# One hybrid transformer step with two attention mixes, gating and squared-ReLU MLP

A Trainium2 kernel in Tile, and a series of changes to it. Each change is traced through the code, then its result is given.

The kernel lists most streamed weight tiles as steps in `wsteps`; `run()` walks the list, issuing loads ahead, preparing weights ahead, running the step's matmuls and then the work registered in `cal`. Each fp32 operand of a weight step is split into a high and a low part, and TensorE adds three products per tile into PSUM, mostly in banks of `pacc`, while `paux` serves transposes and short sums. The MLP alternates up projections with down projections of the previous piece; `up_pair` computes two up units together with seven products, in seven banks plus `Z`. The 4 KiB SBUF tiles share the 48 slots of tag "g", and a slot is freed once all accessors of its tile are done. Semaphores come from the tracked accesses, and `tc.manual_schedule()` keeps each engine's instructions in code order.

## The inputs

The reference program's inputs, by name, type and shape:

~~~text
x_prompt: float32 [1, 128, 2048]
x_sample: float32 [1, 128, 2048]
cache_a_k: float32 [1, 1, 128, 2, 128]
cache_a_v: float32 [1, 1, 128, 2, 128]
cache_b_k: float32 [1, 1, 128, 8, 128]
cache_b_v: float32 [1, 1, 128, 8, 128]
c: float32 [1, 2048]
c_ctx: float32 [2048]
norm1_w: float32 [1, 2048]
norm2_w: float32 [1, 2048]
w_ada: float32 [1, 2048, 12288]
b_ada: float32 [1, 12288]
w_in: float32 [1, 2048, 8704]
q_norm_a: float32 [1, 128]
k_norm_a: float32 [1, 128]
q_norm_b: float32 [1, 128]
k_norm_b: float32 [1, 128]
sink_a: float32 [1, 8]
rpb_b: float32 [1, 8, 15, 31]
w_br_a: float32 [1, 1024, 2048]
w_br_b: float32 [1, 1024, 2048]
w_out: float32 [1, 2048, 2048]
w_up: float32 [1, 2048, 8192]
w_down: float32 [1, 8192, 2048]
~~~

## The kernel

This version passes the check below. Parts that the changes do not touch are left out, as marked.

~~~python
from contextlib import ExitStack
import numpy as np
import concourse.bass as bass
import concourse.tile as tile
from concourse import mybir
from concourse._compat import with_exitstack
from concourse.masks import make_identity
F32 = mybir.dt.float32
F32R = mybir.dt.float32r
BF16 = mybir.dt.bfloat16
AF = mybir.ActivationFunctionType
OP = mybir.AluOpType
AX = mybir.AxisListType
P = 128
D = 2048
KC = D // P
HD = 128
NH = 8
GRID_W = 64
NA_COLS = 16
DFF = 8192
EPS = 1e-6
NEG = -1e30
SCALE = HD ** -0.5
GEN = 48
JOB_GAP = 5
JOB_AT = (0, 1, 3, 6, 8)
POST_AT = {("kvA", 0): -3, ("qA", 0): 0, ("qA", 1): 3, ("kB", 0): 6, ("qB", 0): 9, ("kB", 1): 13, ("qB", 1): 17}
LA = 4
T_AT = (4, 4)
PREP_IN = (4, 6)
LA_OUT = {3: 3, 4: 2, 5: 2, 6: 2, 7: 2, 8: 2}
RL = 4
SS_AT = (56,60,64,68,136,140,146,150)
FB_DVE = 8
DOT_RATE = ((44, 0.5), (52, 1.15), (72, 0.6), (88, 1.4), (112, 1.0), (120, 1.45), (152, 0.95), (168, 1.1))
DOT_G2 = 0, 3.2
DOT_IN = [*range(0, 10), *range(20, 30)]
PIECES = [[2 * i, 2 * i + 1] for i in range(8)]
PLACES = {4: (0, 2, 5, 7), 5: (0, 2, 4, 6, 7), 6: (0, 1, 3, 5, 6, 7), 7: (0, 1, 2, 3, 5, 6, 7), 8: range(8)}
FAST = {p: PLACES[n] for p, n in zip(range(1, 8), (4, 4, 4, 4, 4, 4, 4))}
NFAST, T_PAIR = 4, (10, 12)
LA_MLP, RL_MLP = 3, 3
LA_S = {5: 6, 4: 5, 3: 4, 2: 5, 1: 4}
CHUNKS = [2, 2, 2, 4, 6]
ADA_AT = [None, 3, 11, 18, 23, 29, 34, 39]
XS_AT = {1: 6, 2: 15, 3: 26}
COL = {"qA": 0, "kvA": 1024, "qB": 1536, "kB": 2560, "vB": 3584, "gA": 4608, "gB": 6656}
@with_exitstack
def tile_hybrid_step(ctx: ExitStack, tc: tile.TileContext, a):
    nc = tc.nc
    ctx.enter_context(tc.manual_schedule())
    cp = ctx.enter_context(tc.tile_pool(name="consts", bufs=1))
    gp = ctx.enter_context(tc.tile_pool(name="gen", bufs=GEN))
    sp = ctx.enter_context(tc.tile_pool(name="small", bufs=6))
    pacc = ctx.enter_context(tc.tile_pool(name="pacc", bufs=4, space=bass.MemoryType.PSUM))
    paux = ctx.enter_context(tc.tile_pool(name="paux", bufs=4, space=bass.MemoryType.PSUM))
    act, dve, pe, pool, sync = nc.scalar, nc.vector, nc.tensor, nc.gpsimd, nc.sync
    def G(name, dt=F32):
        return gp.tile([P, 1024], dt, name=name, tag="g")
    def SM(n, name):
        return sp.tile([P, 32], F32, name=name, tag="s", bufs=14)[:, :n]
    def bank(name, pool_=None):
        return (pool_ or paux).tile([P, 512], F32, name=name, tag="b")
    def copy(out, in_):
        act.activation(out, in_, AF.Copy)
    def split(hi, lo, full):
        copy(hi, full)
        dve.tensor_tensor(lo, full, hi.bitcast(F32), op=OP.subtract)
    cols = cp.tile([P, 164], F32, name="cols")
    act.dma_start(cols, a["cols"])
    xnT = [G(f"xnT{g}").rearrange("p (k s t) -> p k s t", k=4, s=2) for g in range(4)]
    for g in range(4):
        sync.dma_start(xnT[g].rearrange("p k s t -> p (k s t)"), a["xT"][g])
    baT = cols[:, 32:128].rearrange("p (a k) -> p a k", k=KC)
    nwT = cols[:, 128:160].rearrange("p (a k) -> p a k", k=KC)
    qkw = cols[:, 160:164]
    wm = G("wm", BF16)[:, 0:512]
    dve.memset(wm, 0.0)
    ps_warm = bank("ps_warm", pacc)
    def warm(n):
        for _ in range(n):
            pe.matmul(ps_warm, wm[:, 0:P], wm, start=True, stop=True)
    onef = cp.tile([P, P], F32, name="onef")
    dve.memset(onef, 1.0)
    pw = cp.tile([P, 64], F32, name="pw")
    pool.memset(pw, -0.5)
    cpad = cp.tile([P, KC, 32], F32, name="cpad")
    pool.memset(cpad, 0.0)
    ident = cp.tile([P, P], F32, name="ident")
    make_identity(nc, ident)
    inv = cp.tile([P, 1], F32, name="inv")
# ... lines 93 to 95 left out
    def rsqrt(out, in_, add):
        n = in_.shape[-1]
        t = SM(n, "rs")
        pool.tensor_scalar(t, in_, add, None, op0=OP.add)
        pool.tensor_tensor(out, t, pw[:, :n], op=OP.pow)
# ... lines 101 to 120 left out
    rt = cp.tile([P, 512], F32, name="rt")
    rD, rB = rt[:, 0:256].rearrange("p (s t) -> p s t", s=2), rt[:, 256:512]
    def stat_tok():
        ss = sp.tile([P, 512], F32, name="ss", tag="S", bufs=2)[:, 0:256]
        copy(ss, ps_ss[:, 0:256])
        for s in range(2):
            pe.matmul(ps_ss[:, 256 + s:257 + s], ss[:, s * P:s * P + P], inv, start=True, stop=True)
        dve.tensor_scalar(r, ps_ss[:, 256:258], EPS, None, op0=OP.add)
        pool.tensor_tensor(r, r, pw[:, 0:2], op=OP.pow)
        for s in range(2):
            dve.tensor_scalar(rD[:, s, :], ident, r[:, s:s + 1], None, op0=OP.mult)
    def stat_all():
        ps_r = bank("ps_r")[:, 0:256]
        pe.matmul(ps_r, onef, rD.rearrange("p s t -> p (s t)"), start=True, stop=True)
        copy(rB, ps_r)
    def x_scale(g, k0=0, k1=4):
        v = xnT[g][:, k0:k1].rearrange("p k s t -> p k (s t)")
        dve.tensor_tensor(v, v, rB.unsqueeze(1).to_broadcast([P, k1 - k0, 256]), op=OP.mult)
    def wsrc(w, k0, c0):
        return w[k0 // 2, c0 // 512]
    wsteps = []
    cal = {}
    def at(i, fn):
        cal.setdefault(i, []).append(fn)
    pre = {}
    loads = []
    def load_at(i, fn):
        loads.append((i, len(loads), fn))
    def add_step(src, mm, key, half=0):
        st = {"half": half, "mm": mm, "key": key, "i": len(wsteps)}
        wsteps.append(st)
        def load():
            st["raw"] = G("raw")
            sync.dma_start(st["raw"], src)
        load_at(st["i"] - LA, load)
    def add_w(w, k0, c0, mm, key):
        for half in range(2):
            add_step(wsrc(w, k0 + 2 * half, c0), mm, key, half)
    def prep_hi(st):
        st["hi"] = G("wH", F32R)
        copy(st["hi"], st["raw"])
    def prep_lo(st, k):
        if k == 0:
            st["lo"] = G("wL", F32R)
        c = slice(512 * k, 512 * k + 512)
        dve.tensor_tensor(st["lo"][:, c], st["raw"][:, c], st["hi"].bitcast(F32)[:, c], op=OP.subtract)
    def prep(st):
        if "prep" in st:
            st.pop("prep")()
            return
        if "hi" not in st:
            prep_hi(st)
        if "lo" not in st:
            st["lo"] = G("wL", F32R)
            dve.tensor_tensor(st["lo"], st["raw"], st["hi"].bitcast(F32), op=OP.subtract)
        st.pop("raw")
        st["hl"] = tuple(st.pop(n).rearrange("p (k n) -> p k n", k=2) for n in ("hi", "lo"))
    prep_next = [0]
    def prep_to(end):
        while prep_next[0] < min(len(wsteps), end):
            prep(wsteps[prep_next[0]])
            prep_next[0] += 1
    la_at, rl_at = {}, {}
    def run():
        loads.sort(key=lambda x: x[:2])
        for st in wsteps:
            while loads and loads[0][0] <= st["i"] + rl_at.get(st["i"], RL):
                loads.pop(0)[2]()
            for j in sorted(j for j in pre if j <= st["i"]):
                for fn in pre.pop(j):
                    fn()
            prep_to(st["i"] + la_at.get(st["i"], LA) + 1)
            st["mm"](st)
            st["hl"] = None
            st["mm"] = None
            for fn in cal.pop(st["i"], []):
                fn()
    def mm3(acc, stat, st, first, last, order=(0, 1)):
        wh, wl = st["hl"]
        for k in range(2):
            kk = 2 * st["half"] + k
            for tb in order:
                sh, sl = stat(kk, tb)
                f, l = first and k == 0, last and k == 1
                pe.matmul(acc[tb], sh, wh[:, k, :], start=f, stop=False)
                pe.matmul(acc[tb], sh, wl[:, k, :], start=False, stop=False)
                pe.matmul(acc[tb], sl, wh[:, k, :], start=False, stop=l)
    def pair_load(box, nsub, fb):
        for q in range(4):
            box[fb, q] = G("araw")
            sync.dma_start(box[fb, q], a["w_pair"][nsub, fb][:, 1024 * q:1024 * q + 1024])
    def pair_mm_q(box, j, fb, q):
        if j == 0 and q == 0:
            box["ps"] = bank("ps_ada")
        raw = box.pop((fb, q)).rearrange("p (k n) -> p k n", k=4)
        for k in range(4):
            pe.matmul(box["ps"][32 * k:32 * k + 32, 256 * j:256 * j + 256], cpad[:, 4 * q + k, :], raw[:, k, :],
                      start=j == 0 and q == 0, stop=j == 1 and q == 3, tile_position=(0, 32 * k))
    def pair_mm(box, j, fb):
        for q in range(4):
            pair_mm_q(box, j, fb, q)
    def ada_evac(box, n=512):
        box["S"] = sp.tile([P, 512], F32, name="S", tag="S", bufs=2)
        copy(box["S"][:, 0:n], box.pop("ps")[:, 0:n])
    mod = {}
    def ada_cols(box, nsub, k0, nk):
        shT, scT = mod[nsub]
        ps = bank("ps_sel")
        for i in range(2 * nk):
            pe.transpose(ps[:, i * P:(i + 1) * P], box["S"][:, i * P:(i + 1) * P], ident)
        ks = slice(k0, k0 + nk)
        t = SM(4 * nk, "t")
        dve.tensor_reduce(t.rearrange("p (i m) -> p i m", m=2),
                          ps[:, 0:2 * nk * P].rearrange("p (i j m) -> p i m j", j=4, m=32)[:, :, 0:2, :],
                          axis=AX.X, op=OP.add)
        tv = t.rearrange("p (k w s) -> p w k s", w=2, s=2)
        for w, dst in ((1, scT), (0, shT)):
            b = baT[:, 3 * nsub + w, ks].unsqueeze(2).to_broadcast([P, nk, 2])
            dve.tensor_tensor(dst[:, ks, :], tv[:, w], b, op=OP.add)
        dve.scalar_tensor_tensor(scT[:, ks, :], scT[:, ks, :], 1.0,
                                 nwT[:, nsub, ks].unsqueeze(2).to_broadcast([P, nk, 2]), op0=OP.add, op1=OP.mult)
    for n in range(2):
        mod[n] = (cp.tile([P, KC, 2], F32, name=f"shT{n}"), cp.tile([P, KC, 2], F32, name=f"scT{n}"))
# ... lines 244 to 256 left out
    def split_h(k0, nk):
        g, ks = k0 // 4, slice(k0 % 4, k0 % 4 + nk)
        split(hH[g][:, ks], hL[g][:, ks], xnT[g][:, ks])
    def h_stat(g):
        return lambda kk, tb: (hH[g][:, kk, tb, :], hL[g][:, kk, tb, :])
# ... lines 262 to 266 left out
    def start_steps(u, k0, nk):
        box = {}
        def mm(st, kt):
            if kt == 0:
                box["acc"] = [bank("acc", pacc) for _ in range(2)]
            acc = box["acc"]
            wh, wl = st["hl"]
            last = kt + 2 == nk
            for k in range(2):
                g, kg = divmod(k0 + kt + k, 4)
                for tb in range(2):
                    sh, sl = hH[g][:, kg, tb, :], hL[g][:, kg, tb, :]
                    pe.matmul(acc[tb], sh, wh[:, k, :], start=kt == 0 and k == 0, stop=False)
                    pe.matmul(acc[tb], sh, wl[:, k, :], start=False, stop=False)
                    pe.matmul(acc[tb], sl, wh[:, k, :], start=False, stop=last and k == 1)
            if not last:
                return
            if k0 == 0:
                units[u] = G(f"u_{u[0]}{u[1]}").rearrange("p (s n) -> p s n", s=2)
            for tb in range(2):
                if k0 == 0:
                    copy(units[u][:, tb, :], acc[tb])
                else:
                    dve.tensor_tensor(units[u][:, tb, :], units[u][:, tb, :], acc[tb], op=OP.add)
            box.clear()
        for kt in range(0, nk, 2):
            add_step(wsrc(w_in, k0 + kt, COL[u[0]] + 512 * u[1]), lambda st, kt=kt: mm(st, kt), u)
    def pre_at(i, fn):
        pre.setdefault(i, []).append(fn)
# ... lines 296 to 322 left out
    for nk in CHUNKS:
        for u in first_units:
            start_steps(u, k0, nk)
        k0 += nk
    def unit(w, c0, ktiles, stat, evac, key, order="both"):
        box = {}
        n = len(ktiles)
        for j, k0 in enumerate(ktiles):
            def mm(st, j=j):
                if j == 0 and st["half"] == 0:
                    box["acc"] = [bank("acc", pacc) for _ in range(2)]
                mm3(box["acc"], stat(j), st, j == 0 and st["half"] == 0, j == n - 1 and st["half"] == 1)
                if j == n - 1 and st["half"] == 1:
                    evac(box["acc"])
            add_w(w, k0, c0, mm, key)
    def unit_raw(u):
        def evac(acc):
            units[u] = G(f"u_{u[0]}{u[1]}").rearrange("p (s n) -> p s n", s=2)
            for tb in range(2):
                copy(units[u][:, tb, :], acc[tb])
        return evac
# ... lines 344 to 347 left out
    def unit_gate(u):
        def evac(acc):
            gates[u] = G(f"g_{u[0]}{u[1]}").rearrange("p (s n) -> p s n", s=2)
            for tb in range(2):
                act.activation(gates[u][:, tb, :], acc[tb], AF.Sigmoid if u in direct else AF.Copy)
        return evac
    direct = {("gA", 2), ("gA", 3)}
    for u in [("gB", n) for n in range(4)] + [("gA", n) for n in range(4)]:
        unit(w_in, COL[u[0]] + 512 * u[1], [0, 4, 8, 12], h_stat, unit_gate(u), u)
    def end_of(key):
        return max(st["i"] for st in wsteps if st["key"] == key)
    K2 = {}
    def load_consts():
        rc = G("rope")[:, 0:256].rearrange("p (a b c) -> p a b c", a=2, b=4)
        sync.dma_start(rc.rearrange("p a b c -> p (a b c)"), a["rope"])
        wb = cp.tile([P, 3, HD], F32, name="wb")
# ... lines 364 to 375 left out
        sk = cp.tile([P, 2, NH], F32, name="sink")
# ... lines 377 to 402 left out
    T = {}
# ... lines 404 to 451 left out
    def v_out(u):
        pool.dma_start(a["new_b_v"][0, 0, :, 4 * u[1]:4 * u[1] + 4, :].rearrange("t h d -> t (h d)"), units[u][:, 0, :])
# ... lines 454 to 468 left out
        def kT(h, b):
            if mix == "A":
                return T["kvA", 0][:, s, g, :] if b == 0 else K2["kTcA"][:, g, :]
            return T["kB", g][:, s, h, :] if b == 0 else K2["kTcB"][:, 4 * g + h, :]
        def v(h, b):
            if mix == "A":
                return units["kvA", 0][:, s, 256 + g * P:256 + (g + 1) * P] if b == 0 else K2["ca"][:, 1, g, :]
            return units["vB", g][:, s, h * P:(h + 1) * P] if b == 0 else K2["cbv"][:, 4 * g + h, :]
# ... lines 477 to 553 left out
    def sigmoids():
        for u in gates:
            if u not in direct:
                t = gates[u].rearrange("p s n -> p (s n)")
                act.activation(t, t, AF.Sigmoid)
# ... lines 559 to 563 left out
    def tT(src, hi, lo):
        for s in range(2):
            ps = bank("ps_T")
            for k in range(4):
                pe.transpose(ps[:, k * P:(k + 1) * P], src[:, s, k * P:(k + 1) * P], ident)
            psv = ps.rearrange("p (k t) -> p k t", k=4)
            copy(hi[:, :, s, :], psv)
            dve.tensor_tensor(lo[:, :, s, :], psv, hi[:, :, s, :].bitcast(F32), op=OP.subtract)
    def HL(name):
        return [G(name + x, F32R).rearrange("p (k s t) -> p k s t", k=4, s=2) for x in "HL"]
    def br_unit(n):
        def evac_a(acc):
            for s in range(2):
                dve.tensor_tensor(gates["gA", n][:, s, :], gates["gA", n][:, s, :], acc[s], op=OP.mult)
# ... lines 578 to 584 left out
        def stat(mix):
            return lambda j: (lambda kk, tb: (oH[mix, j][:, kk, tb, :], oL[mix, j][:, kk, tb, :]))
        unit(a["w_br_a"], 512 * n, [0, 4], stat("A"), evac_a, ("ya", n))
        unit(a["w_br_b"], 512 * n, [0, 4], stat("B"), evac_b, ("yb", n))
        def trans():
            mH[n], mL[n] = HL(f"m{n}")
            tT(mt.pop(n), mH[n], mL[n])
# ... lines 592 to 598 left out
    def load_x(n):
        x1[n] = G(f"x1_{n}").rearrange("p (s n) -> p s n", s=2)
        for s in range(2):
            sync.dma_start(x1[n][:, s, :], xin[s][:, n * 512:(n + 1) * 512])
    ssq2 = cp.tile([P, 2, 4], F32, name="ssq2")
    def resid(which, acc, n, s):
        t = sp.tile([P, 512], F32, name="t", tag="S", bufs=2)
        dve.tensor_tensor(t, gbc[which, n][:, s, :], acc, op=OP.mult)
        dve.tensor_tensor(x1[n][:, s, :], x1[n][:, s, :], t, op=OP.add)
    def square_sum(n, s):
        t = sp.tile([P, 512], F32, name="t", tag="S", bufs=2)
        act.activation(t, x1[n][:, s, :], AF.Square, accum_out=ssq2[:, s, n:n + 1])
    def m_stat(j):
        return lambda kk, tb: (mH[j][:, kk, tb, :], mL[j][:, kk, tb, :])
# ... lines 613 to 615 left out
    def out_unit(n):
        def evac(acc):
            for s in range(2):
                resid("g1", acc[s], n, s)
                square_sum(n, s)
        unit(a["w_out"], 512 * n, [0, 4, 8, 12], m_stat, evac, ("out", n))
    def split_unit(w, c0, stat, evac_s, key, mid):
        box = {"hl": []}
        tiles = [{} for _ in range(4)]
# ... lines 625 to 636 left out
        for j in range(4):
            def mm(st, j=j):
                jj = 2 * j + st["half"]
                if jj == 0:
                    box["acc"] = [bank("acc", pacc) for _ in range(2)]
                box["hl"].append(st["hl"])
                stt = st["hl"]
                for k in range(2):
                    kk = 2 * st["half"] + k
                    sh, sl = stat(j)(kk, 0)
                    pe.matmul(box["acc"][0], sh, stt[0][:, k, :], start=jj == 0 and k == 0, stop=False)
                    pe.matmul(box["acc"][0], sh, stt[1][:, k, :], start=False, stop=False)
                    pe.matmul(box["acc"][0], sl, stt[0][:, k, :], start=False, stop=jj == 7 and k == 1)
                for fn in mid.get((0, jj), []):
                    fn()
                if jj == 7:
                    evac_s(box["acc"][0], 0)
                    pass_s(1, {i: mid.get((1, i), []) for i in range(8)})
                    box.clear()
# ... lines 656 to 659 left out
    def norm2(s):
# ... lines 661 to 665 left out
        for n in range(4):
            if n not in h2f:
                h2f[n] = G(f"h2f{n}").rearrange("p (s n) -> p s n", s=2)
            if n % 2:
                act.activation(h2f[n][:, s, :], x1[n][:, s, :], AF.Copy, scale=r)
            else:
                dve.tensor_scalar(h2f[n][:, s, :], x1[n][:, s, :], r, None, op0=OP.mult)
    def norm2_T(s, g):
        shT, scT = mod[1]
        if g not in h2H:
            h2H[g], h2L[g] = HL(f"h2{g}")
        ps = bank("ps_h2")
# ... lines 678 to 680 left out
        for k in range(4):
            kk = 4 * g + k
            if g % 2:
                dve.tensor_scalar(full[:, k, :], ps[:, k * P:(k + 1) * P], scT[:, kk, s:s + 1], shT[:, kk, s:s + 1],
                                  op0=OP.mult, op1=OP.add)
            else:
                act.activation(full[:, k, :], ps[:, k * P:(k + 1) * P], AF.Identity,
                               scale=scT[:, kk, s:s + 1], bias=shT[:, kk, s:s + 1])
    def norm2_split(s, g):
        split(h2H[g][:, :, s, :], h2L[g][:, :, s, :], h2f[g][:, s, :].rearrange("p (k t) -> p k t", k=4))
    def norm2_at(p, s):
        T, S = (lambda g: lambda: norm2_T(s, g)), (lambda g: lambda: norm2_split(s, g))
        j = T_AT[s]
        return {(p, j): [T(0), T(1), S(0)], (p, j + 1): [T(2), T(3), S(1)], (p, j + 2): [S(2), S(3)]}
    def evac_out3(acc, s):
        resid("g1", acc, 3, s)
        square_sum(3, s)
        norm2(s)
    split_unit(a["w_out"], 512 * 3, m_stat, evac_out3, ("out", 3), norm2_at(1, 0))
    aH, aL = {}, {}
    up_r = {}
    def h2_stat(j):
        return lambda kk, tb: (h2H[j][:, kk, tb, :], h2L[j][:, kk, tb, :])
    def up_evac(n, acc, s):
        if n not in up_r:
            up_r[n] = G(f"up{n}").rearrange("p (s n) -> p s n", s=2)
        act.activation(up_r[n][:, s, :], acc, AF.Relu)
        act.activation(up_r[n][:, s, :], up_r[n][:, s, :], AF.Square)
    dp = ctx.enter_context(tc.tile_pool(name="dram", bufs=1, space=bass.MemoryType.DRAM))
    x1d = {}
    def x1_away(n):
        x1d[n] = dp.tile([P, 1024], F32, name=f"x1d{n}")
        sync.dma_start(x1d[n], x1.pop(n).rearrange("p s n -> p (s n)"))
    def x1_back(n):
        t = G(f"x1b_{n}")
        sync.dma_start(t, x1d[n])
        x1[n] = t.rearrange("p (s n) -> p s n", s=2)
    def up_T(n):
        aH[n], aL[n] = HL(f"a{n}")
        tT(up_r.pop(n), aH[n], aL[n])
    def up_unit(n):
        w, c0 = a["w_up"], 512 * n
        if n == 0:
            split_unit(w, c0, h2_stat, lambda acc, s: up_evac(0, acc, s), ("up", 0), norm2_at(0, 1))
        else:
            unit(w, c0, [0, 4, 8, 12], h2_stat,
                 lambda acc: [up_evac(n, acc[s], s) for s in range(2)], ("up", n))
        if n != PIECES[0][1]:
            at(end_of(("up", n)) + 2, lambda: up_T(n))
    def last_unit(w, c0, ktiles, stat, evac_s, key):
        box = {"hl": {}}
        n = 2 * len(ktiles)
        def mms(q, tb):
            wh, wl = box["hl"][q]
            for k in range(2):
                sh, sl = stat(q // 2)(2 * (q % 2) + k, tb)
                pe.matmul(box["acc"][tb], sh, wh[:, k, :], start=q == 0 and k == 0, stop=False)
                pe.matmul(box["acc"][tb], sh, wl[:, k, :], start=False, stop=False)
                pe.matmul(box["acc"][tb], sl, wh[:, k, :], start=False, stop=q == n - 1 and k == 1)
        for j, k0 in enumerate(ktiles):
            def mm(st, j=j):
                q = 2 * j + st["half"]
                if q == 0:
                    box["acc"] = [bank("acc", pacc) for _ in range(2)]
                box["hl"][q] = st["hl"]
                mms(q, 0)
                if q < n - 2:
                    mms(q, 1)
                if q == n - 1:
                    evac_s(box["acc"], 0)
                    mms(q - 1, 1)
                    mms(q, 1)
                    evac_s(box["acc"], 1)
                    box.clear()
            add_w(w, k0, c0, mm, key)
    sH, sL = {}, {}
    def fast_stat(g):
        h = h2f[g].rearrange("p s (q k t) -> p s q k t", q=2, k=2)
        a11, a12, a21, a22 = (h[:, s, :, k, :] for s in range(2) for k in range(2))
        full = G("sfull")
        t = full.rearrange("p (c q t) -> p c q t", c=4, q=2)
        sH[g], sL[g] = (G(f"s{x}{g}", F32R) for x in "HL")
        dve.tensor_tensor(t[:, 0], a21, a22, op=OP.subtract)
        dve.tensor_tensor(t[:, 1], t[:, 0], a11, op=OP.subtract)
        dve.tensor_tensor(t[:, 2], a11, a21, op=OP.subtract)
        dve.tensor_tensor(t[:, 3], a12, t[:, 1], op=OP.add)
        split(sH[g], sL[g], full)
        sH[g], sL[g] = (x.rearrange("p (c q t) -> p c q t", c=4, q=2) for x in (sH[g], sL[g]))
    def up_pair(p):
        n0, n1 = PIECES[p]
        w, box, key = a["w_up"], {}, ("up", n0)
        fast = FAST[p]
        def mm(name, stat, hi, lo, l, finish=()):
            acc, f = box[name], name not in box["begun"]
            box["begun"].add(name)
            pe.matmul(acc, stat[0], hi, start=f, stop=False)
            pe.matmul(acc, stat[0], lo, start=False, stop=False)
            pe.matmul(acc, stat[1], hi, start=False, stop=l)
        def x(j, k, s):
            g, kk = j // 2, 2 * (j % 2) + k
            return h2H[g][:, kk, s, :], h2L[g][:, kk, s, :]
        def sc(j, c):
            return sH[j // 2][:, c, j % 2, :], sL[j // 2][:, c, j % 2, :]
        def open_banks():
            box["begun"] = set()
            for name in ("Q1", "Q6", "Q2", "Q7"):
                box[name] = bank(name, pacc)
            for name in ("Q3", "Q4", "Q5") + (("Z",) if len(fast) < 8 else ()):
                box[name] = bank(name)
        kinds = [i in fast for i in range(8)]
        assert kinds[0] and kinds[-1]
        jf, js = iter(range(len(fast))), iter(range(len(fast), 8))
        for pos, is_fast in enumerate(kinds):
            end = pos == 7
            if not is_fast:
                j = next(js)
                for i, (n, names) in enumerate(((n0, ("Q2", "Q4")), (n1, ("Q3", "Z")))):
                    lastz = not any(not k for k in kinds[pos + 1:])
                    def plain(st, j=j, names=names, lastz=lastz):
                        wh, wl = st["hl"]
                        for k in range(2):
                            for s in range(2):
                                mm(names[s], x(j, k, s), wh[:, k, :], wl[:, k, :], names[s] == "Z" and lastz and k == 1)
                    add_step(wsrc(w, 2 * j, 512 * n), plain, key)
                continue
            j = next(jf)
            b = {}
            def prep_x(b=b):
                b["XH"] = G("XH", F32R)
                copy(b["XH"], b["x"]["raw"])
            def prep_y(b=b):
                X, Y = b["x"].pop("raw"), b["y"].pop("raw")
# ... lines 813 to 823 left out
                dve.tensor_tensor(b["XL"], X, b["XH"].bitcast(F32), op=OP.subtract)
                dve.tensor_tensor(b["tL"], t, b["tH"].bitcast(F32), op=OP.subtract)
                dve.tensor_tensor(b["uL"], Y, b["uH"].bitcast(F32), op=OP.subtract)
            def mm_x(st, b=b, j=j, pos=pos, end=end):
                if pos == 0:
                    open_banks()
                mm("Q1", x(j, 0, 0), b["XH"][:, 0:512], b["XL"][:, 0:512], end)
                if not end:
                    mm("Q3", sc(j, 3), b["XH"][:, 512:1024], b["XL"][:, 512:1024], False)
            def mm_y(st, b=b, j=j, pos=pos, end=end):
                u0, u1 = (G(f"up{n}").rearrange("p (s n) -> p s n", s=2) for n in (n0, n1)) if end else (None, None)
                if end:
                    copy(u0[:, 0, :], box["Q1"])
                lo, hi = slice(0, 512), slice(512, 1024)
                todo = [("Q6", sc(j, 1), b["uH"][:, lo], b["uL"][:, lo]), ("Q2", x(j, 1, 0), b["YB"][:, lo], b["YB"][:, hi]),
                        ("Q7", sc(j, 2), b["tH"][:, hi], b["tL"][:, hi]), ("Q4", x(j, 1, 1), b["uH"][:, hi], b["uL"][:, hi]),
                        ("Q5", sc(j, 0), b["tH"][:, lo], b["tL"][:, lo])]
                if end:
                    todo.append(("Q3", sc(j, 3), b["XH"][:, hi], b["XL"][:, hi]))
                else:
                    todo = [todo[i] for i in ((1, 4, 3, 0, 2) if pos == 0 else (1, 4, 2, 3, 0))]
                add, sub = OP.add, OP.subtract
                post = {"Q6": [(u1[:, 0, :], u0[:, 0, :], "Q6", add)], "Q2": [(u0[:, 0, :], u0[:, 0, :], "Q2", add)],
                        "Q7": [(u1[:, 1, :], u1[:, 0, :], "Q7", add)], "Q4": [(u0[:, 1, :], u1[:, 1, :], "Q4", add)],
                        "Q5": [(u1[:, 0, :], "Q5", u1[:, 0, :], sub), (u1[:, 1, :], "Q5", u1[:, 1, :], sub)]
                        + ([(u1[:, 1, :], u1[:, 1, :], "Z", add)] if "Z" in box else []),
                        "Q3": [(u1[:, 0, :], u1[:, 0, :], "Q3", add)]} if end else {}
                for name, stat, h, l in todo:
                    mm(name, stat, h, l, end)
                    for out, i0, i1, op in post.get(name, []):
                        dve.tensor_tensor(out, *(box[v] if isinstance(v, str) else v for v in (i0, i1)), op=op)
                b.clear()
                if end:
                    for n, u in ((n0, u0), (n1, u1)):
                        up_r[n] = u
                        for f in (AF.Relu, AF.Square):
                            act.activation(u.rearrange("p s n -> p (s n)"), u.rearrange("p s n -> p (s n)"), f)
                    box.clear()
            for i, (nm, pf, mf) in enumerate((("x", prep_x, mm_x), ("y", prep_y, mm_y))):
                add_step(a["w_upF"][p - 1, j, i], mf, key)
                b[nm] = wsteps[-1]
                wsteps[-1]["prep"] = pf
    dsum = {}
    last = len(PIECES) - 1
    def gate_sum(n):
        d = dsum.pop(n)
        for s in range(2):
            dve.tensor_tensor(d[:, s, :], d[:, s, :], gbc["g2", n][:, s, :], op=OP.mult)
            dve.tensor_tensor(x1[n][:, s, :], x1[n][:, s, :], d[:, s, :], op=OP.add)
    def out_s(acc, n, s):
        resid("g2", acc[s], n, s)
        out = a["y_prompt"] if s == 0 else a["y_sample"]
        sync.dma_start(out[0][:, n * 512:(n + 1) * 512], x1[n][:, s, :])
    def down_unit(p, n):
        def evac(acc):
            if p == 0:
                dsum[n] = G(f"dsum{n}").rearrange("p (s n) -> p s n", s=2)
            for s in range(2):
                if p == last:
                    out_s(acc, n, s)
                elif p == 0:
                    copy(dsum[n][:, s, :], acc[s])
                else:
                    dve.tensor_tensor(dsum[n][:, s, :], dsum[n][:, s, :], acc[s], op=OP.add)
        def stat(j):
            return lambda kk, tb: (aH[PIECES[p][j]][:, kk, tb, :], aL[PIECES[p][j]][:, kk, tb, :])
        if p == last and n == 3:
            last_unit(a["w_down"], 512 * n, [4 * j for j in PIECES[p]], stat, lambda acc, s: out_s(acc, n, s), ("down", p, n))
            return
        unit(a["w_down"], 512 * n, [4 * j for j in PIECES[p]], stat, evac, ("down", p, n))
        if p == last - 1:
            at(end_of(("down", p, n)) + 3, lambda: gate_sum(n))
    for n in PIECES[0]:
        up_unit(n)
    for n in range(4):
        at(end_of(("up", 0)) + 1 + n, lambda n=n: x1_away(n))
    for g in range((NFAST + 1) // 2):
        at(end_of(("up", 0)) + 1 + g, lambda g=g: fast_stat(g))
    for p in range(len(PIECES)):
        if p < last and p + 1 not in FAST:
            for n in PIECES[p + 1]:
                up_unit(n)
        elif p < last:
            up_pair(p + 1)
            for n, i in zip(PIECES[p + 1], T_PAIR):
                at(len(wsteps) + i, lambda n=n: up_T(n))
            if p == 0:
                at(len(wsteps), lambda: up_T(PIECES[0][1]))
        for n in range(4):
            down_unit(p, n)
    def ex(i, fn):
        extra.setdefault(i, []).append(fn)
    extra = {}
    gcol = {n: cp.tile([P, 2, KC], F32, name=f"gc_{n}") for n in ("g1", "g2")}
    cB = {}
    def load_cond(h, tag):
        for s in range(2):
            cB[s, h, tag] = G(f"cB{s}")
            sync.dma_start(cB[s, h, tag], a["crow"][s:s + 1, 1024 * h:1024 * h + 1024].partition_broadcast(P))
    def silu_cond(s, h, tag):
        t, c = G("sgB"), cB[s, h, tag]
        act.activation(t, c, AF.Sigmoid)
        dve.tensor_tensor(c, c, t, op=OP.mult)
    def dot_load(box, job, h):
        which, fb = job
        box["raw"] = G("aT")
        src = a["w_gT"][which == "g2", fb, h] if which in gcol else a["w_adaT"][which, fb - FB_DVE, h]
        sync.dma_start(box["raw"], src)
    def dot(box, job, h, s, tag):
        which, fb = job
        if which in gcol:
            dst, part = gcol[which][:, s, fb:fb + 1], 2 + 3 * (which == "g2")
        else:
            dst, part = mod[1][which][:, fb, s:s + 1], 3 + which
        out = box["raw"] if s else sp.tile([P, 1024], BF16, name="junk", tag="S", bufs=2)
        dve.tensor_tensor_reduce(out, box["raw"], cB[s, h, tag], 1.0, dst if h else baT[:, part, fb:fb + 1],
                                 OP.mult, OP.add, dst)
    def dot_end():
        scT = mod[1][1][:, FB_DVE:KC, :]
        nw = nwT[:, 1, FB_DVE:KC].unsqueeze(2).to_broadcast([P, KC - FB_DVE, 2])
        dve.scalar_tensor_tensor(scT, scT, 1.0, nw, op0=OP.add, op1=OP.mult)
    grow = {}
    def gate_rows(which):
        ps = bank("ps_gr")
        pe.transpose(ps[0:2 * KC, 0:P], gcol[which].rearrange("p s k -> p (s k)"), ident)
        row = sp.tile([P, 512], F32, name="grow", tag="S", bufs=2)[0:2 * KC, 0:P]
        copy(row, ps[0:2 * KC, 0:P])
        grow[which] = dp.tile([2 * KC, P], F32, name=f"gr_{which}")
        sync.dma_start(grow[which], row)
    def gate_bc(which, n):
        gbc[which, n] = G(f"{which}_{n}").rearrange("p (s n) -> p s n", s=2)
        rows = grow[which].rearrange("(s k) f -> s (k f)", s=2)
        for s in range(2):
            sync.dma_start(gbc[which, n][:, s, :], rows[s:s + 1, 512 * n:512 * n + 512].partition_broadcast(P))
    def place(jobs, i0, rate, end):
        out, credit, i = [], 0.0, i0
        for job in jobs:
            while credit < 2.45:
                credit += [r for j, r in rate if j <= i][-1]
                i += 1
            credit -= 2.45
            out.append((i, job))
        assert i < end, (i, end)
        return out
    def dots(jobs, tag):
        for h in range(2):
            i0 = min(i for i, (job, hh) in jobs if hh == h)
            load_at(i0 - 5, lambda h=h: load_cond(h, tag))
            for s in range(2):
                ex(i0 - 3 + s, lambda s=s, h=h: silu_cond(s, h, tag))
        for i, (job, h) in jobs:
            box = {}
            load_at(i - 2, lambda box=box, job=job, h=h: dot_load(box, job, h))
            for s in range(2):
                ex(i + s, lambda box=box, job=job, h=h, s=s: dot(box, job, h, s, tag))
    g1 = [("g1", fb) for fb in range(KC)]
    ss = [(w, fb) for fb in range(FB_DVE, KC) for w in range(2)]
    placed = place([(j, 0) for j in g1 + ss] + [(j, 1) for j in g1 + ss], DOT_RATE[0][0], DOT_RATE, end_of(("out", 2)))
    dots(placed, "a")
    ex(placed[-1][0] + 2, dot_end)
    i = 2 + max(i for i, (job, h) in placed if job[0] == "g1")
    assert i + 6 < end_of(("out", 0)), i
    ex(i, lambda: gate_rows("g1"))
    for n in range(4):
        load_at(max(i + 6, end_of(("out", n)) - 6), lambda n=n: gate_bc("g1", n))
    for c in range(FB_DVE // 2):
        box = {}
        for j in range(2):
            i = SS_AT[2 * c + j]
            load_at(i, lambda box=box, c=c, j=j: pair_load(box, 1, 2 * c + j))
            ex(i, lambda box=box, c=c, j=j: pair_mm(box, j, 2 * c + j))
        ex(i, lambda box=box: ada_evac(box))
        ex(i + 1, lambda box=box, c=c: ada_cols(box, 1, 2 * c, 2))
    assert i + 1 <= end_of(("out", 2)), (i, end_of(("out", 2)))
    first_down = end_of(("up", PIECES[1][0])) + 1
    free = [i for i in range(first_down, len(wsteps)) if (i - first_down) % 32 in DOT_IN]
    g2 = [(free[int(DOT_G2[0] + DOT_G2[1] * n)], (("g2", n % KC), n // KC)) for n in range(2 * KC)]
    dots(g2, "b")
    i = g2[-1][0] + 2
    while wsteps[i]["key"][0] != "down":
        i += 1
    ex(i, lambda: gate_rows("g2"))
    for n in range(4):
        e = end_of(("down", last - 1, n))
        assert i + 6 < e
        load_at(e - 6, lambda n=n: gate_bc("g2", n))
        load_at(e - 6, lambda n=n: x1_back(n))
    e = end_of(("out", 3))
    for i in range(88, 120):
        la_at[i] = 3
    for i in range(end_of(("up", 1)), len(wsteps)):
        la_at[i], rl_at[i] = LA_MLP, RL_MLP
        if wsteps[i]["key"][0] == "down":
            to = min([j for j in range(i, len(wsteps)) if wsteps[j]["key"][0] == "up"], default=10 ** 9) - i
            la_at[i] = LA_S.get(to, LA_MLP)
    for i, v in LA_OUT.items():
        la_at[e + i] = v
    for i, fns in extra.items():
        cal[i] = fns + cal.get(i, [])
    run()
    assert not cal and not pre, (sorted(cal), sorted(pre))
_INS = ["x_prompt", "x_sample", "cache_a_k", "cache_a_v", "cache_b_k", "cache_b_v", "c", "c_ctx", "norm1_w", "norm2_w",
        "w_ada", "b_ada", "w_in", "q_norm_a", "k_norm_a", "q_norm_b", "k_norm_b", "sink_a", "rpb_b", "w_br_a", "w_br_b",
        "w_out", "w_up", "w_down"]
_OUTS = [("y_prompt", (1, 128, 2048)), ("y_sample", (1, 128, 2048)), ("new_a_k", (1, 1, 128, 2, 128)),
         ("new_a_v", (1, 1, 128, 2, 128)), ("new_b_k", (1, 1, 128, 8, 128)), ("new_b_v", (1, 1, 128, 8, 128))]
def _rope_table():
    n = HD // 4
    pos = np.arange(128)
    inv = np.float32(10000.0) ** (-np.arange(n, dtype=np.float32) / np.float32(n))
    out = np.zeros((128, 2, 4, n), np.float32)
    for i, p in enumerate((pos // GRID_W, pos % GRID_W)):
        ang = p.astype(np.float32)[:, None] * inv
        out[:, 0, 2 * i] = out[:, 0, 2 * i + 1] = np.cos(ang)
        out[:, 1, 2 * i], out[:, 1, 2 * i + 1] = -np.sin(ang), np.sin(ang)
    return out.reshape(128, 2 * HD)
def _layout(x):
    def tiles(w, n=512):
        k, m = w.shape
        return w.reshape(k // 256, 2, P, m // n, n).transpose(0, 3, 2, 1, 4).reshape(k // 256, m // n, P, 2 * n)
    out = {n: x[n] for n in ("x_prompt", "x_sample", "b_ada", "q_norm_a", "k_norm_a", "q_norm_b", "k_norm_b", "sink_a",
                             "cache_a_v", "cache_b_v")}
    for n in ("w_in", "w_br_a", "w_br_b", "w_out", "w_up", "w_down"):
        out[n] = tiles(x[n][0])
    wu = x["w_up"][0].reshape(8, 2, P, 8, 2, 512)
    wu = wu[:NFAST, :, :, 1:]
    f = [np.concatenate([wu[:, 0, :, :, 0], wu[:, 1, :, :, 1]], -1), np.concatenate([wu[:, 0, :, :, 1], wu[:, 1, :, :, 0]], -1)]
    out["w_upF"] = np.stack(f, 0).transpose(3, 1, 0, 2, 4)
    out["xT"] = np.stack([x["x_prompt"][0], x["x_sample"][0]]).reshape(2, P, 4, 4, P).transpose(2, 4, 3, 0, 1).reshape(4, P, 1024)
    rows = np.concatenate([x["c_ctx"], x["c"][0], x["b_ada"][0], x["norm1_w"][0], x["norm2_w"][0]]
                          + [x[n][0] for n in ("q_norm_a", "k_norm_a", "q_norm_b", "k_norm_b")])
    out["cols"] = rows.reshape(164, P).T
    ada = x["w_ada"][0]
    pairs = []
    for p in (0, 3):
        w = ada[:, p * D:(p + 2) * D].reshape(KC, P, 2, KC, P)
        pairs.append(w.transpose(3, 1, 0, 2, 4).reshape(KC, P, KC * 2 * P))
    out["w_pair"] = np.stack(pairs)
    def rows_of(part, f0):
        w = ada[:, part * D + f0 * P:(part + 1) * D]
        return w.reshape(2, 1024, KC - f0, P).transpose(2, 0, 3, 1)
    out["w_adaT"] = np.stack([rows_of(p, FB_DVE) for p in (3, 4)])
    out["w_gT"] = np.stack([rows_of(p, 0) for p in (2, 5)])
    out["crow"] = np.stack([x["c_ctx"], x["c"][0]])
    out["cache_a_kT"] = x["cache_a_k"][0, 0].transpose(2, 1, 0)
    out["cache_b_kT"] = x["cache_b_k"][0, 0].transpose(2, 1, 0)
    q, k = np.arange(P)[:, None], np.arange(P)[None, :]
    rpb = x["rpb_b"][0]
    dr = k // GRID_W - q // GRID_W + rpb.shape[1] // 2
    dc = np.clip(k % GRID_W - q % GRID_W + rpb.shape[2] // 2, 0, rpb.shape[2] - 1)
    out["rpb_qk"] = rpb[:, dr, dc].transpose(1, 0, 2).reshape(P, NH * P)
    return {n: np.ascontiguousarray(v) for n, v in out.items()}
def kernel(**inputs):
    import concourse.bacc as bacc
    from concourse.bass_utils import run_bass_kernel_spmd
    nc = bacc.Bacc("TRN2", target_bir_lowering=False, num_devices=1)
    arrays, aps = {}, {}
    given = _layout({n: np.asarray(inputs[n]) for n in _INS})
    given["rope"] = _rope_table()
    for n, v in given.items():
        arrays[f"in_{n}"] = v
        aps[n] = nc.dram_tensor(f"in_{n}", v.shape, mybir.dt.from_np(v.dtype), kind="ExternalInput").ap()
    for n, shape in _OUTS:
        aps[n] = nc.dram_tensor(f"out_{n}", shape, F32, kind="ExternalOutput").ap()
    with tile.TileContext(nc) as tc:
        tile_hybrid_step(tc, aps)
    r = run_bass_kernel_spmd(nc, [arrays], core_ids=[0])
    return tuple(r.results[0][f"out_{n}"] for n, _ in _OUTS)
~~~

## The check

Each version is built for the chip and then run in the instruction-level simulator with its race detector on. The run must end, and the outputs must be finite and agree with the reference within bounds. A version can fail by a data race (a PSUM bank conflict among them), a semaphore race, a deadlock, NaN or inf, wrong values, a read of memory that it has not written, or a refusal by the build. The simulator fills memory that was never written with NaN and refuses most reads of bytes that still belong to an earlier tile. Tile gives a tile its slot at its first write; tiles of one tag take their slots in the order in which the code first writes them, while other ready work may be reordered; a deadlock over slots is found when the kernel is built.

## Change 1, to the kernel above

~~~diff
--- before.py
+++ after.py
@@ -184,7 +184,7 @@
     def run():
         loads.sort(key=lambda x: x[:2])
         for st in wsteps:
-            while loads and loads[0][0] <= st["i"] + rl_at.get(st["i"], RL):
+            while loads and loads[0][0] <= st["i"] + RL:
                 loads.pop(0)[2]()
             for j in sorted(j for j in pre if j <= st["i"]):
                 for fn in pre.pop(j):
~~~

The change makes `run()` use the fixed `RL` of 4 at every step, so loads in the MLP part, where `rl_at` held 3, are issued one step earlier. Two things are to be checked: whether the 48 slots of tag "g" hold every tile live at the earlier first writes, and whether each earlier load, such as `gate_bc` or `x1_back`, still follows the write of what it reads.

A weight load has the key `st["i"] - LA`, so with `RL` 4 the raws at step i reach i + 8 instead of i + 7. The fullest step is the fifth-last down step, where `LA_S` gives 6. Standing are 8 `h2H`/`h2L`, 4 `sH`/`sL`, 4 `dsum`, 2 `cB`, 4 `aH`/`aL` of this piece, 2 of the next and one `up_r`: 25. `DOT_IN` leaves no `aT` there. Three prepared steps and six raws add 12. Two ordinary preparations add a net one each and `XH` makes 40. The seven further names in `prep_y`, `XL`, `tH`, `tL`, `uH`, `uL`, `YB` and `t`, make 47. The 48 slots hold.

Counted from `first_down`, the last g2 dot is at 157, and `gate_rows("g2")` moves on to the down step 160. `("down", 6, 0)` ends at 195, so key `e - 6` is issued at 185, after `grow` is written. `x1_back` reads `x1d`, which `x1_away` filled just after `("up", 0)`. Both reads still follow their writes.

Verdict: it passes the check.

Result: the version passed the check.

## Change 2, on top of change 1

~~~diff
--- before.py
+++ after.py
@@ -34,14 +34,11 @@
 SS_AT = (56,60,64,68,136,140,146,150)
 FB_DVE = 8
 DOT_RATE = ((44, 0.5), (52, 1.15), (72, 0.6), (88, 1.4), (112, 1.0), (120, 1.45), (152, 0.95), (168, 1.1))
-DOT_G2 = 0, 3.2
-DOT_IN = [*range(0, 10), *range(20, 30)]
+DOT_G2 = 8, 3.2
 PIECES = [[2 * i, 2 * i + 1] for i in range(8)]
-PLACES = {4: (0, 2, 5, 7), 5: (0, 2, 4, 6, 7), 6: (0, 1, 3, 5, 6, 7), 7: (0, 1, 2, 3, 5, 6, 7), 8: range(8)}
-FAST = {p: PLACES[n] for p, n in zip(range(1, 8), (4, 4, 4, 4, 4, 4, 4))}
-NFAST, T_PAIR = 4, (10, 12)
-LA_MLP, RL_MLP = 3, 3
-LA_S = {5: 6, 4: 5, 3: 4, 2: 5, 1: 4}
+FAST = {}
+NFAST, T_PAIR = 5, (10, 12)
+LA_MLP = 2
 CHUNKS = [2, 2, 2, 4, 6]
 ADA_AT = [None, 3, 11, 18, 23, 29, 34, 39]
 XS_AT = {1: 6, 2: 15, 3: 26}
@@ -180,7 +177,7 @@
         while prep_next[0] < min(len(wsteps), end):
             prep(wsteps[prep_next[0]])
             prep_next[0] += 1
-    la_at, rl_at = {}, {}
+    la_at = {}
     def run():
         loads.sort(key=lambda x: x[:2])
         for st in wsteps:
@@ -706,15 +703,6 @@
             up_r[n] = G(f"up{n}").rearrange("p (s n) -> p s n", s=2)
         act.activation(up_r[n][:, s, :], acc, AF.Relu)
         act.activation(up_r[n][:, s, :], up_r[n][:, s, :], AF.Square)
-    dp = ctx.enter_context(tc.tile_pool(name="dram", bufs=1, space=bass.MemoryType.DRAM))
-    x1d = {}
-    def x1_away(n):
-        x1d[n] = dp.tile([P, 1024], F32, name=f"x1d{n}")
-        sync.dma_start(x1d[n], x1.pop(n).rearrange("p s n -> p (s n)"))
-    def x1_back(n):
-        t = G(f"x1b_{n}")
-        sync.dma_start(t, x1d[n])
-        x1[n] = t.rearrange("p (s n) -> p s n", s=2)
     def up_T(n):
         aH[n], aL[n] = HL(f"a{n}")
         tT(up_r.pop(n), aH[n], aL[n])
@@ -725,8 +713,7 @@
         else:
             unit(w, c0, [0, 4, 8, 12], h2_stat,
                  lambda acc: [up_evac(n, acc[s], s) for s in range(2)], ("up", n))
-        if n != PIECES[0][1]:
-            at(end_of(("up", n)) + 2, lambda: up_T(n))
+        at(end_of(("up", n)) + 2, lambda: up_T(n))
     def last_unit(w, c0, ktiles, stat, evac_s, key):
         box = {"hl": {}}
         n = 2 * len(ktiles)
@@ -783,13 +770,16 @@
             return sH[j // 2][:, c, j % 2, :], sL[j // 2][:, c, j % 2, :]
         def open_banks():
             box["begun"] = set()
-            for name in ("Q1", "Q6", "Q2", "Q7"):
+            for name in ("Q1", "Q2", "Q6", "Q7"):
                 box[name] = bank(name, pacc)
             for name in ("Q3", "Q4", "Q5") + (("Z",) if len(fast) < 8 else ()):
                 box[name] = bank(name)
-        kinds = [i in fast for i in range(8)]
+        order = sorted(range(8), key=lambda i: i)
+        kinds = [i in fast for i in order]
         assert kinds[0] and kinds[-1]
-        jf, js = iter(range(len(fast))), iter(range(len(fast), 8))
+        jf = iter(range(NFAST))
+        js = iter(range(NFAST, 8))
+        nf = 0
         for pos, is_fast in enumerate(kinds):
             end = pos == 7
             if not is_fast:
@@ -830,7 +820,7 @@
                 mm("Q1", x(j, 0, 0), b["XH"][:, 0:512], b["XL"][:, 0:512], end)
                 if not end:
                     mm("Q3", sc(j, 3), b["XH"][:, 512:1024], b["XL"][:, 512:1024], False)
-            def mm_y(st, b=b, j=j, pos=pos, end=end):
+            def mm_y(st, b=b, j=j, end=end):
                 u0, u1 = (G(f"up{n}").rearrange("p (s n) -> p s n", s=2) for n in (n0, n1)) if end else (None, None)
                 if end:
                     copy(u0[:, 0, :], box["Q1"])
@@ -840,8 +830,6 @@
                         ("Q5", sc(j, 0), b["tH"][:, lo], b["tL"][:, lo])]
                 if end:
                     todo.append(("Q3", sc(j, 3), b["XH"][:, hi], b["XL"][:, hi]))
-                else:
-                    todo = [todo[i] for i in ((1, 4, 3, 0, 2) if pos == 0 else (1, 4, 2, 3, 0))]
                 add, sub = OP.add, OP.subtract
                 post = {"Q6": [(u1[:, 0, :], u0[:, 0, :], "Q6", add)], "Q2": [(u0[:, 0, :], u0[:, 0, :], "Q2", add)],
                         "Q7": [(u1[:, 1, :], u1[:, 0, :], "Q7", add)], "Q4": [(u0[:, 1, :], u1[:, 1, :], "Q4", add)],
@@ -895,8 +883,6 @@
             at(end_of(("down", p, n)) + 3, lambda: gate_sum(n))
     for n in PIECES[0]:
         up_unit(n)
-    for n in range(4):
-        at(end_of(("up", 0)) + 1 + n, lambda n=n: x1_away(n))
     for g in range((NFAST + 1) // 2):
         at(end_of(("up", 0)) + 1 + g, lambda g=g: fast_stat(g))
     for p in range(len(PIECES)):
@@ -907,13 +893,12 @@
             up_pair(p + 1)
             for n, i in zip(PIECES[p + 1], T_PAIR):
                 at(len(wsteps) + i, lambda n=n: up_T(n))
-            if p == 0:
-                at(len(wsteps), lambda: up_T(PIECES[0][1]))
         for n in range(4):
             down_unit(p, n)
     def ex(i, fn):
         extra.setdefault(i, []).append(fn)
     extra = {}
+    dp = ctx.enter_context(tc.tile_pool(name="dram", bufs=1, space=bass.MemoryType.DRAM))
     gcol = {n: cp.tile([P, 2, KC], F32, name=f"gc_{n}") for n in ("g1", "g2")}
     cB = {}
     def load_cond(h, tag):
@@ -995,27 +980,20 @@
         ex(i, lambda box=box: ada_evac(box))
         ex(i + 1, lambda box=box, c=c: ada_cols(box, 1, 2 * c, 2))
     assert i + 1 <= end_of(("out", 2)), (i, end_of(("out", 2)))
-    first_down = end_of(("up", PIECES[1][0])) + 1
-    free = [i for i in range(first_down, len(wsteps)) if (i - first_down) % 32 in DOT_IN]
-    g2 = [(free[int(DOT_G2[0] + DOT_G2[1] * n)], (("g2", n % KC), n // KC)) for n in range(2 * KC)]
+    i0 = end_of(("up", 1)) + DOT_G2[0]
+    g2 = [(i0 + int(DOT_G2[1] * n), (("g2", n % KC), n // KC)) for n in range(2 * KC)]
     dots(g2, "b")
     i = g2[-1][0] + 2
-    while wsteps[i]["key"][0] != "down":
-        i += 1
     ex(i, lambda: gate_rows("g2"))
     for n in range(4):
         e = end_of(("down", last - 1, n))
         assert i + 6 < e
         load_at(e - 6, lambda n=n: gate_bc("g2", n))
-        load_at(e - 6, lambda n=n: x1_back(n))
     e = end_of(("out", 3))
     for i in range(88, 120):
         la_at[i] = 3
     for i in range(end_of(("up", 1)), len(wsteps)):
-        la_at[i], rl_at[i] = LA_MLP, RL_MLP
-        if wsteps[i]["key"][0] == "down":
-            to = min([j for j in range(i, len(wsteps)) if wsteps[j]["key"][0] == "up"], default=10 ** 9) - i
-            la_at[i] = LA_S.get(to, LA_MLP)
+        la_at[i] = LA_MLP
     for i, v in LA_OUT.items():
         la_at[e + i] = v
     for i, fns in extra.items():
~~~

The change empties `FAST` so every up projection uses `up_unit`, keeps `x1` in SBUF, and simplifies the look-ahead and the `g2` dot placement. Two things are to be checked: whether the 48 slots of tag "g" hold `x1`, `sH`, `sL` and the streamed weights together, and whether `gate_rows("g2")` follows the last `g2` dot and precedes every `gate_bc` load that reads `grow`.

`fast_stat` still fills six `sH` and `sL` tiles during `("up", 1)`, but after `split` only `sc` in `up_pair` reads them, and the empty `FAST` sends every piece to `up_unit`. A slot's release depends on the tile's accessors, so these end with `split`. Later the standing tiles are at most 8 `h2H`/`h2L`, 4 `x1`, 4 `dsum` and 8 `aH`/`aL`: 24. With look-ahead 2 and loads eight steps ahead, a step holds 4 prepared tiles, 7 raws and 2 being prepared: 13. Dots add at most 4 `cB` and 3 `aT`. The sum is 44 of 48; `sgB` and the one extra tile of `up_T` come after the matmuls, when the stream holds 10.

Call `end_of(("up", 1))` U. The last dot starts at U+8+99 = U+107 and its second half is at U+108; `gate_rows("g2")` runs at U+109. A piece takes 32 steps, so `("down", 6, 0)` ends at U+212 and its `gate_bc` load is issued at U+202. `grow` is written long before.

Verdict: it passes the check.

Result: the version passed the check.

## Change 3, on top of change 2

~~~diff
--- before.py
+++ after.py
@@ -36,7 +36,7 @@
 DOT_RATE = ((44, 0.5), (52, 1.15), (72, 0.6), (88, 1.4), (112, 1.0), (120, 1.45), (152, 0.95), (168, 1.1))
 DOT_G2 = 8, 3.2
 PIECES = [[2 * i, 2 * i + 1] for i in range(8)]
-FAST = {}
+FAST = {p: (0, 2, 4, 6, 7) for p in range(1, 8)}
 NFAST, T_PAIR = 5, (10, 12)
 LA_MLP = 2
 CHUNKS = [2, 2, 2, 4, 6]
@@ -886,10 +886,7 @@
     for g in range((NFAST + 1) // 2):
         at(end_of(("up", 0)) + 1 + g, lambda g=g: fast_stat(g))
     for p in range(len(PIECES)):
-        if p < last and p + 1 not in FAST:
-            for n in PIECES[p + 1]:
-                up_unit(n)
-        elif p < last:
+        if p < last:
             up_pair(p + 1)
             for n, i in zip(PIECES[p + 1], T_PAIR):
                 at(len(wsteps) + i, lambda n=n: up_T(n))
~~~

The change fills `FAST` with five fast positions for pieces 1 to 7 and has the piece loop call `up_pair` for every next piece. Two things are to be checked: whether `gate_rows("g2")` and `up_T` can each get a `paux` bank at the step where they run, and whether the 48 slots of tag "g" hold the tiles of `up_pair` beside the resident `x1`.

Call `end_of(("up", 1))` U; each `up_pair` takes 16 steps and each set of down units 16, so `up_pair(4)` covers U+97 to U+112. `paux` has `bufs=4`. With five fast places `open_banks` takes `Q3`, `Q4`, `Q5` and `Z` there, first written at U+97, U+98, U+98 and U+100, and `post` reads them only in the last `mm_y` at U+112.

`up_T(1)` at U+2 finds a bank, because `Z` is unwritten then, and the later `up_T` calls fall in down steps. `gate_rows("g2")` does not. The last dot is at U+8+99, so it runs at U+109 and its `pe.transpose` into `ps_gr` needs a fifth bank. Under `tc.manual_schedule()` that transpose stands before the matmuls of U+110 to U+112 on PE. Those matmuls must run before `post` can read and free a bank, and the transpose waits for a bank: the circle is closed.

The "g" slots do not enter, since no free slot of that tag gives `ps_gr` a bank. The build deadlocks.

Verdict: it deadlocks.

Result: the version deadlocked.

~~~text
DeadlockException: Deadlock detected!
Tile ps_gr_8948 (needed by I-8949, InstMatmult from kernel.py::930) is waiting for a slot of tag 'b' of pool 'paux' (bufs=4); all of that tag's slots are held by Q3_8684, Q4_8685, Q5_8686, Z_8687.
If the tiles on a line above must be live at the same time, raise bufs= for their tag or give some of them another tag.
  line 1063, in kernel: with tile.TileContext(nc) as tc:
~~~

## Change 4, on top of change 2

~~~diff
--- before.py
+++ after.py
@@ -36,7 +36,7 @@
 DOT_RATE = ((44, 0.5), (52, 1.15), (72, 0.6), (88, 1.4), (112, 1.0), (120, 1.45), (152, 0.95), (168, 1.1))
 DOT_G2 = 8, 3.2
 PIECES = [[2 * i, 2 * i + 1] for i in range(8)]
-FAST = {}
+FAST = {p: (0, 2, 4, 6, 7) for p in range(1, 8)}
 NFAST, T_PAIR = 5, (10, 12)
 LA_MLP = 2
 CHUNKS = [2, 2, 2, 4, 6]
~~~

The change fills `FAST` with the places (0, 2, 4, 6, 7) for pieces 1 to 7, so the existing branch selects `up_pair` for them. Two things are to be checked: whether the shape of `w_upF` and the tiles in `sH` and `sL` cover every fast index `up_pair` uses, and whether `ps_gr` and `ps_T` find a free `paux` slot while `up_pair` has its banks open.

`_layout` keeps `wu[:NFAST, :, :, 1:]`, so `w_upF` has shape (7, 5, 2, 128, 1024) and serves `p - 1` from 0 to 6, `j` from 0 to 4 and `i` from 0 to 1. `fast_stat` runs for g = 0, 1, 2 during `("up", 1)`, which covers `j // 2` up to 2. Every fast index is backed.

Each `up_pair` comes to hold four `paux` banks: `Q3`, `Q4`, `Q5` from its first two steps and `Z` from its fourth, all until `post` in its sixteenth. `ps_T` passes: `up_T(0)` runs before the first `up_pair`, `up_T(1)` in its second step, before `Z` is written, and the rest run in down steps. With U for `end_of(("up", 1))`, `gate_rows("g2")` is set at U+8+99+2 = U+109, the thirteenth step of `up_pair(4)`, which spans U+97 to U+112.

There four of four banks are held. The transpose into `ps_gr` waits on PE for one. The Trainium skill's page "TensorE: Matmul & The Clock Gate" has matmuls start in program order, and `tc.manual_schedule()` keeps the code's order, so the matmuls of U+110 to U+112 stay behind it. Without them `post` never frees a bank: a deadlock.

Verdict: it deadlocks.

Result: the version deadlocked.

~~~text
DeadlockException: Deadlock detected!
Tile ps_gr_8948 (needed by I-8949, InstMatmult from kernel.py::933) is waiting for a slot of tag 'b' of pool 'paux' (bufs=4); all of that tag's slots are held by Q3_8684, Q4_8685, Q5_8686, Z_8687.
If the tiles on a line above must be live at the same time, raise bufs= for their tag or give some of them another tag.
  line 1066, in kernel: with tile.TileContext(nc) as tc:
~~~

## Change 5, on top of change 2

~~~diff
--- before.py
+++ after.py
@@ -883,18 +883,14 @@
             at(end_of(("down", p, n)) + 3, lambda: gate_sum(n))
     for n in PIECES[0]:
         up_unit(n)
-    for g in range((NFAST + 1) // 2):
-        at(end_of(("up", 0)) + 1 + g, lambda g=g: fast_stat(g))
     for p in range(len(PIECES)):
-        if p < last and p + 1 not in FAST:
-            for n in PIECES[p + 1]:
-                up_unit(n)
-        elif p < last:
-            up_pair(p + 1)
-            for n, i in zip(PIECES[p + 1], T_PAIR):
-                at(len(wsteps) + i, lambda n=n: up_T(n))
+        nxt = PIECES[p + 1] if p + 1 < len(PIECES) else []
+        for n in nxt[:1]:
+            up_unit(n)
         for n in range(4):
             down_unit(p, n)
+        for n in nxt[1:]:
+            up_unit(n)
     def ex(i, fn):
         extra.setdefault(i, []).append(fn)
     extra = {}
~~~

The change drops the `fast_stat` and `up_pair` calls and places the next piece's first up unit before the current piece's down units and its second after them. Two things are to be checked: whether `up_T` fills `aH` and `aL` of the last up unit before the final `down_unit` reads them, and whether the "g" slots suffice for tiles live in the new order.

The last pass with a next piece is p = 6: `up_unit(14)`, four down units, `up_unit(15)`; p = 7 then adds only its down units. Call `end_of(("up", 15))` E. `at(end_of(("up", n)) + 2, lambda: up_T(n))` runs `up_T(15)` after the matmuls of E+2. `down_unit(7, 0)` takes E+1 to E+4: j = 0 reads `aH[14]` in E+1 and E+2, j = 1 reads `aH[15]` from E+3, and `stat` looks the entry up only when the step runs. `aH[14]` was filled during `("down", 6, 0)`. The tiles therefore exist one step before their first read. For earlier pieces a whole up unit of 8 steps lies between.

In "g" the standing tiles are 8 `h2H`/`h2L`, 4 `x1`, 4 `dsum`, 4 `aH`/`aL` of the current piece and 2 of the next: 22. The weight stream holds 4 prepared tiles, 7 raws and 2 in preparation: 13. Dots add at most 4 `cB` and 3 `aT`. That is 42 of 48; inside `up_T` one `up_r` is extra, and `sgB` is one more. The four `gbc` tiles of `g2` load long after the last dot, when those 7 are gone.

Verdict: it passes the check.

Result: the version passed the check.

## Change 6, on top of change 2

~~~diff
--- before.py
+++ after.py
@@ -992,8 +992,6 @@
     e = end_of(("out", 3))
     for i in range(88, 120):
         la_at[i] = 3
-    for i in range(end_of(("up", 1)), len(wsteps)):
-        la_at[i] = LA_MLP
     for i, v in LA_OUT.items():
         la_at[e + i] = v
     for i, fns in extra.items():
~~~

The change removes the loop that sets `la_at` to `LA_MLP` from the end of `("up", 1)` on, so those steps prepare weights `LA`, or 4, steps ahead instead of 2. Two things are to be checked: whether the 48 slots of tag "g" hold the additional `wH` and `wL` tiles beside the MLP tiles, and whether each step's `raw` load is issued before its earlier `prep`.

With no entry in `la_at`, `prep_to(st["i"] + la_at.get(st["i"], LA) + 1)` prepares up to step i + 4. When step i starts, steps i to i + 3 are prepared, 8 tiles, and raws i + 4 to i + 8 are loaded, 5; the preparation itself adds 2, so the stream peaks at 15. The standing tiles are at most 8 `h2H`/`h2L`, 4 `x1`, 4 `dsum` and 8 `aH`/`aL` of two pieces: 24. Dots add up to 4 `cB` while the two halves overlap and 3 `aT`, each live for eight steps with dots at least three apart. The sum is 46 of 48. `sgB` and the extra tile in `up_T` come after the matmuls, when the stream has fallen to 12.

The load of step j has the key j − 4 and `run()` pops keys up to `st["i"] + RL`, so it is issued at step j − 8. `prep` of step j now comes at j − 4, and within one step the load loop precedes `prep_to`. In these steps each `st["raw"]` load is issued four steps before it is read.

Verdict: it passes the check.

Result: the version passed the check.

## Change 7, on top of change 2

~~~diff
--- before.py
+++ after.py
@@ -1023,10 +1023,6 @@
                              "cache_a_v", "cache_b_v")}
     for n in ("w_in", "w_br_a", "w_br_b", "w_out", "w_up", "w_down"):
         out[n] = tiles(x[n][0])
-    wu = x["w_up"][0].reshape(8, 2, P, 8, 2, 512)
-    wu = wu[:NFAST, :, :, 1:]
-    f = [np.concatenate([wu[:, 0, :, :, 0], wu[:, 1, :, :, 1]], -1), np.concatenate([wu[:, 0, :, :, 1], wu[:, 1, :, :, 0]], -1)]
-    out["w_upF"] = np.stack(f, 0).transpose(3, 1, 0, 2, 4)
     out["xT"] = np.stack([x["x_prompt"][0], x["x_sample"][0]]).reshape(2, P, 4, 4, P).transpose(2, 4, 3, 0, 1).reshape(4, P, 1024)
     rows = np.concatenate([x["c_ctx"], x["c"][0], x["b_ada"][0], x["norm1_w"][0], x["norm2_w"][0]]
                           + [x[n][0] for n in ("q_norm_a", "k_norm_a", "q_norm_b", "k_norm_b")])
~~~

The change removes the building of `w_upF` from `_layout`, so that input is neither computed nor declared as a DRAM tensor. Two things are to be checked: whether no code executed while the kernel is built looks up `a["w_upF"]`, and whether the remaining lines of `_layout` and `kernel` use neither `wu`, `f` nor the removed entry.

The printed lookup of the entry is `add_step(a["w_upF"][p - 1, j, i], mf, key)` inside `up_pair`. A function body is evaluated only when called, and `up_pair(p + 1)` is called in the branch `elif p < last:`. With `FAST = {}` the test `p < last and p + 1 not in FAST` is true for p = 0 to 6, and for p = 7 neither branch is taken. All 14 later up units go through `up_unit`, which reads `a["w_up"]`. No lookup of the removed key is executed.

In `_layout`, `wu` and `f` are bound and used only in the four removed lines; `rows_of(part, f0)` has its own parameter. `reshape`, slicing and `np.concatenate` left `x["w_up"]` unchanged, and `out["w_up"]` is still filled by `tiles(x[n][0])` in the loop above. `kernel` declares its inputs with `for n, v in given.items():`, so a missing key simply gives no DRAM tensor, and the arrays passed to the run come from the same loop. `NFAST` remains defined for the `fast_stat` loop.

Verdict: it passes the check.

Result: the version passed the check.
